# A change to a kernel

A Trainium2 kernel in raw Bass. Each change is traced through the code before it is run; then its result is given, and at the end why.

## The inputs

From the reference program:

~~~python
D_MODEL = 1024
BATCH = 1
SEQ = 256
DEPTH = 2
N_RET_HEADS = 4
RET_HEAD_DIM = 128
RET_WIDTH = N_RET_HEADS * RET_HEAD_DIM
POOL_WINDOWS = (2, 4, 8, 16)
POOL_GROUP_DIM = 128
POOL_WIDTH = len(POOL_WINDOWS) * POOL_GROUP_DIM
MIX_WIDTH = RET_WIDTH + POOL_WIDTH
IN_WIDTH = 4 * RET_WIDTH + POOL_WIDTH
CHUNK = 128
ROPE_BASE = 10000.0
CONV_WIDTH = 31
D_FF = -(-8 * D_MODEL // (3 * 256)) * 256
EPS = 1e-6
N_EVEN = (DEPTH + 1) // 2
N_ODD = DEPTH // 2
N_MIXERS = 2
CONV_WIDTH_2 = 3
HEAD_DIM = 64
N_Q_HEADS = D_MODEL // HEAD_DIM
N_KV_HEADS = 4
GROUP = N_Q_HEADS // N_KV_HEADS
WINDOW = 128
BLOCK = 128
D_FF_2 = ((8 * D_MODEL // 3 + 255) // 256) * 256
QKV_WIDTH = (N_Q_HEADS + 2 * N_KV_HEADS) * HEAD_DIM
N_CONV_LAYERS = (DEPTH + 1) // 2
N_ATTN_LAYERS = DEPTH // 2
_drawn_inputs = setup_inputs
def setup_inputs(seed=0):
    out = dict(first_inputs(seed))
    for name, value in second_inputs(seed + 1).items():
        if name != "x":
            out[name + "_2"] = value
    return out
def setup_inputs(seed=0):
    import zlib
    import numpy as np
    out = dict(_drawn_inputs(seed))
    spreads = {}
    factors = {'conv_b_pw1': 7.315,
     'conv_b_dw': 3.604,
     'conv_ln_b': 7.818,
     'conv_b_pw2': 4.713,
     'attn_q_gain_2': 5.508,
     'attn_k_gain_2': 7.588,
     'attn_sinks_2': 74.83}
    for name, (base, spread) in spreads.items():
        noise = np.random.default_rng([zlib.crc32(name.encode()), seed]).standard_normal(out[name].shape)
        drawn = base * np.exp(spread * noise) if base else spread * noise
        out[name] = __import__('jax').numpy.asarray(drawn.astype(out[name].dtype))
    for name, factor in factors.items():
        out[name] = (out[name] * factor).astype(out[name].dtype)
    return out
~~~

## The kernel

This version passes the check below. Parts that the changes do not touch are left out, as marked.

~~~python
from contextlib import ExitStack
import numpy as np
import concourse.bass as bass
from concourse import mybir
F32 = mybir.dt.float32
F32R = mybir.dt.float32r
I32 = mybir.dt.int32
ALU = mybir.AluOpType
ACT = mybir.ActivationFunctionType
AX = mybir.AxisListType
P = 128
D = 1024
T = 256
KD = D // P
FF = 2816
KF = FF // P
EPS = 1e-6
PIECE = 1024
CHUNK = 2 * PIECE
# ... lines 20 to 25 stand in the diff
N_CONF = 4
N_SHORT = 4
N_ATT = 6
COLS = {}
_at = 0
for _name, _n in (("mix_g", 16), ("inv", 1), ("sgn", 1), ("ffn_g", 16), ("fin_g", 8), ("ret_g", 4), ("pool_s", 4), ("b_pw1", 16),
                  ("w_dw", 256), ("b_dw", 8), ("ln_g", 8), ("ln_b", 8), ("b_pw2", 8), ("w_c3", 24),
                  ("mix2_g", 16), ("ffn2_g", 16), ("q_g", 1), ("k_g", 1)):
    COLS[_name] = _at
    _at += _n
NCOL = _at
FIRST_COLS = 18
C_ID, C_DEC, C_NEG, C_COR, C_MASK = 0, 128, 128 + 1024, 1536, 1600
NCONST = 1632
# ... lines 40 to 48 left out
G_QK, G_V, G_U, G_G, G_MO = 0, 64, 96, 128, 160
# ... lines 50 to 52 left out
TILES = 2944
# ... lines 54 to 56 left out
def _marks():
    at = set(range(7, TILES, 8))
    for g in G_FFN:
        at |= {g + UP_TILES + KF * (n + 1) - 1 for n in range(KD)}
    for g, n_outer in ((G_MO, N_RET), (G_PW2, N_CONF), (G_CO, N_SHORT), (G_WO, N_ATT)):
        at |= {g + 8 * n_outer + (8 - n_outer) * (j + 1) - 1 for j in range(KD)}
    return at
MARKS = _marks()
MARKED = list(np.cumsum([g in MARKS for g in range(TILES)]))
def upto(g):
    assert g in MARKS
    return int(MARKED[g])
# ... lines 69 to 91 left out
def x_done(i, k):
    return KD * i + k + 1
# ... lines 94 to 103 left out
def att_banks():
# ... lines 105 to 113 left out
    at = {key: free[n % 4] for n, key in enumerate(order)}
    before = {key: order[n - 4] if n >= 4 else None for n, key in enumerate(order)}
    return at, before
# ... lines 117 to 119 left out
        self.sem, self.n = sem, 0
# ... lines 121 to 124 left out
def model_kernel(nc, w, poolw, xT, pos, cols, rows, consts, shifts, out):
    ctx = ExitStack()
    with ctx:
        def sb(name, shape, dt=F32):
            return ctx.enter_context(nc.sbuf_tensor(name, shape, dt))
        def sem(name):
            return ctx.enter_context(nc.semaphore(name))
        raw_t = sb("raw_t", [P, RAW, CHUNK])
        hi_t = sb("hi_t", [P, RING, PIECE], F32R)
        lo_t = sb("lo_t", [P, RING, PIECE], F32R)
        h = sb("h", [P, KD, T])
        x2 = sb("x2", [P, KD, 2, T], F32R)
        f2 = sb("f2", [P, KF, 2, T], F32R)
        xh, xl, fh, fl = x2[:, :, 0, :], x2[:, :, 1, :], f2[:, :, 0, :], f2[:, :, 1, :]
        cst = sb("cst", [P, NCONST])
        col = sb("col", [P, NCOL])
        row = sb("row", [P, NROW])
        pw = sb("pw", [P, 4, P])
        one = sb("one", [P, P])
# ... lines 144 to 147 left out
        sq = sb("sq", [P, 2, T])
        dg4 = sb("dg", [P, 4, P])
        st = sb("st", [P, 6, 2])
        ssum2 = sb("ssum2", [P, T])
        gg = sb("gg", [P, KD])
# ... lines 153 to 162 stand in the diff
        s_dg, s_spread, s_rbc = sem("dg"), sem("spread"), sem("rbc")
        s_fh, s_fl = sem("fh"), sem("fl")
        dv, pl = Own(sem("dve_own")), Own(sem("pool_own"))
        def colv(name, i):
            return col[:, COLS[name] + i:COLS[name] + i + 1]
        def scratch(off, n):
            return scr[:, off:off + n]
        GAIN = {0: ("mix_g", 0), 1: ("ffn_g", 0), 2: ("mix_g", 8), 3: ("ffn_g", 8),
# ... lines 171 to 190 stand in the diff
                if 0 <= c - G_PW1 // 16 - 5 < KD:
                    send_unit(e, c - G_PW1 // 16 - 5)
                load_chunk(e, c)
            for n in range(KD):
                e.wait_ge(s_h, h_done(8, n))
                e.dma_start(out[:, n, :], h[:, n, :]).then_inc(s_out, 16)
            e.wait_ge(s_out, 16 * KD)
# ... lines 198 to 207 stand in the diff
                e.wait_ge(s_tiles, upto(8 * (p - RING) + 7))
            e.activation(hi_t[:, p % RING, :], raw_of(p), ACT.Copy).then_inc(s_hi, 1)
        def split_lo(e, p):
            if p >= RING:
                e.wait_ge(s_tiles, upto(8 * (p - RING) + 7))
# ... lines 213 to 219 stand in the diff
                hi_next[0] += 1
        def lo_to(e, c):
            while lo_next[0] < PIECES and 8 * (lo_next[0] - 3) + 3 <= c:
                split_lo(e, lo_next[0])
                lo_next[0] += 1
        def act_xh(e, i, k):
            if i:
                e.wait_ge(s_h, h_done(i, k))
            e.activation(xh[:, k, :], h[:, k, :], ACT.Copy, scale=gain(i, k)).then_inc(s_xh, 1)
        def dve_xl(e, i, k):
            e.wait_ge(s_xh, x_done(i, k))
            e.scalar_tensor_tensor(xl[:, k, :], h[:, k, :], gain(i, k), xh[:, k, :].bitcast(F32), ALU.mult,
                                   ALU.subtract).then_inc(s_xl, 1)
        def act_square(e, i, k):
            two = i == 4
            for n, (dst, by) in enumerate(((ssum, {}), (ssum2, {"scale": colv("fin_g", k)}))[:1 + two]):
                if k == 0:
                    if i and n == 0:
                        e.wait_ge(s_col_sums, i)
                    e.activation(dst[:, :], h[:, 0, :], ACT.Square, **by).then_inc(s_sq, 1)
                else:
                    add = ADD_AT[i] + (k - 1) * (1 + two) + n
                    if add >= 2:
                        e.wait_ge(s_ssum, add - 1)
                    e.activation(sq[:, add % 2, :], h[:, k, :], ACT.Square, **by).then_inc(s_sq, 1)
# ... lines 245 to 256 left out
        def piece(e, g):
            p, r = divmod(g, 8)
            return p % RING, r
        def tile(e, g, dst, k, parts, first, last, arrives=None):
            slot, r = piece(e, g)
            c = slice(r * P, (r + 1) * P)
            if r == 0:
                e.wait_ge(s_hi, g // 8 + 1)
            if arrives:
                e.wait_ge(*arrives[0])
            e.matmul(dst, hi_t[:, slot, c], parts[:, k, 0, :], start=first, stop=False, skip_group_check=True)
            if arrives:
                e.wait_ge(*arrives[1])
            e.matmul(dst, hi_t[:, slot, c], parts[:, k, 1, :], start=False, stop=False, skip_group_check=True)
            if r == 0:
                e.wait_ge(s_lo, g // 8 + 1)
            m = e.matmul(dst, lo_t[:, slot, c], parts[:, k, 0, :], start=False, stop=last, skip_group_check=True)
            if g in MARKS:
                m.then_inc(s_tiles, 1)
        def broad_run(e, g, to, ks, parts, last_k, arrives=None):
            n, at = len(to), g // 8 + 1
            if g % 8 == 0:
                e.wait_ge(s_hi, at)
            for j in range(n):
# ... lines 281 to 284 left out
                e.matmul(halves(banks[:, to[j], :]), hi_t[:, slot, r * P:(r + 1) * P], parts[:, ks[j], :, :],
                         start=ks[j] == 0, stop=False, skip_group_check=True)
            if g % 8 == 0:
                e.wait_ge(s_lo, at)
            for j in range(n):
                slot, r = piece(e, g + j)
                m = e.matmul(banks[:, to[j], 0:T], lo_t[:, slot, r * P:(r + 1) * P], parts[:, ks[j], 0, :],
                             start=False, stop=ks[j] == last_k, skip_group_check=True)
                assert j == n - 1 or g + j not in MARKS
            if g + n - 1 in MARKS:
                m.then_inc(s_tiles, 1)
        def strip(e, g, dsts, k, first, last, arrives=None):
            slot, r = piece(e, g)
            c = slice(r * P, (r + 4) * P)
            for i in range(2):
                t = slice(i * P, (i + 1) * P)
                if r == 0 and i == 0:
                    e.wait_ge(s_hi, g // 8 + 1)
                if arrives and i == 0:
                    e.wait_ge(*arrives[0])
                e.matmul(dsts[i], xh[:, k, t], hi_t[:, slot, c], start=first, stop=False, skip_group_check=True)
                if arrives and i == 0:
                    e.wait_ge(*arrives[1])
                e.matmul(dsts[i], xl[:, k, t], hi_t[:, slot, c], start=False, stop=False, skip_group_check=True)
                if r == 0 and i == 0:
                    e.wait_ge(s_lo, g // 8 + 1)
                m = e.matmul(dsts[i], xh[:, k, t], lo_t[:, slot, c], start=False, stop=last, skip_group_check=True)
            if g + 3 in MARKS:
                m.then_inc(s_tiles, 1)
        def x_of(i, k):
            return (s_xh, x_done(i, k)), (s_xl, x_done(i, k))
        def f_of(s, n):
            return (s_fh, f_done(s, n)), (s_fl, f_done(s, n))
        def plain(e, dst, lhs, rhs, start=True, stop=True):
            return e.matmul(dst, lhs, rhs, start=start, stop=stop, skip_group_check=True)
        def pe_col_sums(e, i):
            ps = banks[:, rms_bank(i), :]
            e.wait_ge(s_ssum, squares_in(i))
            for n, sums in enumerate((ssum, ssum2)[:2 if i == 4 else 1]):
                for a in range(2):
                    m = plain(e, ps[:, 2 * n + a:2 * n + a + 1], sums[:, a * P:(a + 1) * P], one[:, 0:1])
            m.then_inc(s_col_sums, 1)
        def dve_mean(e, i):
            e.wait_ge(s_col_sums, i + 1)
            m = e.tensor_scalar(st[:, 0, :], banks[:, rms_bank(i), 0:2], 1.0 / D, EPS, ALU.mult, ALU.add)
            if i == 4:
                m = e.tensor_scalar(st[:, 2, :], banks[:, rms_bank(i), 2:4], 1.0 / D, None, ALU.mult)
            m.then_inc(s_mean, 1)
        def pool_pow(e, i):
            e.wait_ge(s_mean, i + 1)
            e.tensor_tensor(st[:, 1, :], st[:, 0, :], mh[:, 0:2], ALU.pow).then_inc(s_pow, 1)
        def dve_dg(e, i):
            e.wait_ge(s_pow, i + 1)
            for n in range(4 if i == 4 else 2):
                src = st[:, 3 if i == 4 and n < 2 else 1, n % 2:n % 2 + 1]
                e.tensor_scalar(dg4[:, n, :], ident, src, None, ALU.mult).then_inc(s_dg, 1)
        def pe_spread(e, i):
            n = 4 if i == 4 else 2
            e.wait_ge(s_dg, DG_AT[i] + n)
            plain(e, banks[:, rms_bank(i), 0:n * P], one[:, :],
# ... lines 345 to 354 left out
        def pair_of(u, half):
            return banks[:, PAIRS[u % 3]:PAIRS[u % 3] + 2, half * T:(half + 1) * T]
        def pe_ffn(e, f):
            i, g0, s = 2 * f + 1, G_FFN[f], 2 * f + 1
            for k in range(KD):
                both = [PAIRS[v] + t for v in range(WIDE) for t in range(2)]
                broad_run(e, g0 + 4 * k, both, [k] * 4, x2, KD - 1, lambda k: x_of(i, k))
            for u in range(WIDE, KF):
                if u >= len(PAIRS):
                    e.wait_ge(s_up, KF * f + u - len(PAIRS) + 1)
                for t in range(2):
                    if u == 2 and t == 0:
                        pe_col_sums(e, i)
                    broad_run(e, g0 + 16 * u + 8 * t, [PAIRS[u % 3] + t] * KD, range(KD), x2, KD - 1)
# ... lines 369 to 380 left out
        def dve_ffn(e, f):
# ... lines 382 to 385 left out
            def low(u):
                e.wait_ge(s_fh, f_done(s, u))
                e.tensor_tensor(fl[:, u, :], m_ring[u % 2], fh[:, u, :].bitcast(F32), ALU.subtract).then_inc(s_fl, 1)
# ... lines 389 to 391 left out
            lo_to(e, g0 + 32)
# ... lines 393 to 396 left out
            lo_to(e, g0 + 48)
            dve_rbc(e, i)
            for u in range(KF):
                c = g0 + max(16 * (u + 1), 48)
                lo_to(e, c)
# ... lines 402 to 406 left out
                lo_to(e, c + 3)
                if u:
                    gate(u - 1)
                    lo_to(e, c + (11 if u > 1 else 3))
                    low(u - 1)
            gate(KF - 1)
            lo_to(e, g0 + UP_TILES + 19)
            low(KF - 1)
            for n in range(KD):
                c = g0 + UP_TILES + KF * (n + 1)
                lo_to(e, c)
                e.wait_ge(s_tiles, upto(c - 1))
# ... lines 419 to 422 left out
                if i + 1 < 8:
                    if n < KD - 1:
                        lo_to(e, c + 10)
                    dve_xl(e, i + 1, n)
                    if n < KD - 1:
                        lo_to(e, c + 18)
                    dve_square(e, i + 1, n)
        def act_ffn(e, f):
            i, g0, s = 2 * f + 1, G_FFN[f], 2 * f + 1
            def high(u):
                e.wait_ge(s_gated, KF * f + u + 1)
                e.activation(fh[:, u, :], m_ring[u % 2], ACT.Copy).then_inc(s_fh, 1)
            def side(u):
                e.wait_ge(s_tiles, upto(g0 + 16 * max(u, 1) + 15))
                if u >= 2:
                    e.wait_ge(s_up, KF * f + u - 1)
                e.activation(halves(b_ring[u % 2]), pair_of(u, 1), ACT.Copy).then_inc(s_side, 1)
            hi_to(e, g0 + 32)
            side(0)
            side(1)
            for u in range(KF):
                c = g0 + max(16 * (u + 1), 48)
                hi_to(e, c)
                if u >= WIDE:
                    side(u)
                hi_to(e, c + 3)
# ... lines 449 to 452 left out
                if u:
                    high(u - 1)
                    hi_to(e, c + (11 if u > 1 else 3))
            high(KF - 1)
            hi_to(e, g0 + UP_TILES + 19)
            for n in range(KD):
                c = g0 + UP_TILES + KF * (n + 1)
                hi_to(e, c)
                if i + 1 < 8:
                    act_xh(e, i + 1, n)
                    if n < KD - 1:
                        hi_to(e, c + 10)
                    act_square(e, i + 1, n)
# ... lines 466 to 473 left out
        def pe_out_blocks(e, s, g0, n_outer, order, first, last):
            for b in range(first, last):
# ... lines 476 to 480 left out
        def dve_out(e, s, g0, n_outer, bias=None):
            i = s + 1
            def parts(pair):
# ... lines 484 to 486 left out
            for pair in range(4):
                c = g0 + 8 * n_outer + (8 - n_outer) * (2 * pair + 2)
                lo_to(e, c)
                e.wait_ge(s_tiles, upto(c - 1))
# ... lines 491 to 498 left out
                if pair:
                    parts(pair - 1)
            parts(3)
        def act_out(e, s, g0, n_outer):
            i = s + 1
            for pair in range(4):
                c = g0 + 8 * n_outer + (8 - n_outer) * (2 * pair + 2)
                hi_to(e, c)
                for j in (2 * pair, 2 * pair + 1):
# ... lines 508 to 545 stand in the diff
            e.wait_ge(dv.sem, n)
            n = dv.mark(e.tensor_scalar(w1, w0, colv("inv", 0), None, ALU.mult))
            e.wait_ge(dv.sem, n)
# ... lines 549 to 560 stand in the diff
            dve_square(e, 0, 5)
            e.wait_ge(dv.sem, n)
            n = dv.mark(e.scalar_tensor_tensor(w0, w1, HALF_PI, kk, ALU.add, ALU.add))
            dve_square(e, 0, 6)
            e.wait_ge(dv.sem, n)
# ... lines 566 to 572 stand in the diff
        UPW = 16 + T
        cosr, sinr = scratch(4 * T, T), scratch(5 * T, T)
        qk = scratch(6 * T, 8 * T).rearrange("p (a b) -> p a b", a=8)
        vt = scratch(14 * T, 4 * T).rearrange("p (a b) -> p a b", a=2)
        gs = scratch(18 * T, 4 * T).rearrange("p (a b) -> p a b", a=4)
        up = scratch(22 * T, 4 * UPW).rearrange("p (a b) -> p a b", a=4)
        R0 = 22 * T + 4 * UPW
        ta = [scratch(R0 + n * 512, 512) for n in range(2)]
# ... lines 581 to 584 left out
        wide = [scratch(R1, UPW), scratch(R1 + UPW, UPW)]
        y_ap = [cos, sin, cosr, sinr]
        oT, o2 = qk[:, 0:4, :], qk[:, 4:8, :]
        gst = up[:, 0, 0:16]
        assert R1 + 4 * 384 <= SCR
        s_swap, s_qk, s_v, s_u, s_win, s_y = sem("swap"), sem("qk"), sem("v"), sem("u"), sem("win"), sem("y")
# ... lines 591 to 607 stand in the diff
                e.wait_ge(s_qk, u + 1)
                for t in range(2):
                    for k in range(KD):
                        tile(e, G_U + 16 * u + 8 * t + k, banks[:, u, t * T:(t + 1) * T], k, x2, k == 0, k == KD - 1)
            for u in range(2):
                e.wait_ge(s_qk, u + 3)
                for t in range(2):
                    for k in range(KD):
                        c = 16 * u + 8 * t + k
                        tile(e, G_G + c, banks[:, 2 + u, t * T:(t + 1) * T], k, x2, k == 0, k == KD - 1)
# ... lines 618 to 629 left out
            for half in range(2):
                ps = banks[:, 6 + half, :]
                e.wait_ge(s_pw, 16)
                e.wait_ge(s_y, 2 * half + 2)
                for a in range(2):
                    gi = 2 * half + a
# ... lines 636 to 639 left out
            for pr in range(2):
                e.wait_ge(s_oT, pr + 1)
                plain(e, banks[:, pr, :], one[:, :], oT[:, 2 * pr:2 * pr + 2, :]).then_inc(s_mu, 1)
                pe_out_blocks(e, 0, G_MO, N_RET, RET_ORDER, 4 + 8 * pr, 12 + 8 * pr)
            e.wait_ge(s_fl, f_done(0, 1))
            for hd in range(4):
                e.wait_ge(s_osq, hd // 2 + 1)
                for a in range(2):
                    m = plain(e, banks[:, 6, 2 * hd + a:2 * hd + a + 1], o2[:, hd, a * P:(a + 1) * P], one[:, 0:1])
# ... lines 649 to 651 left out
            for pr in range(2):
                e.wait_ge(s_d, pr + 1)
                plain(e, banks[:, pr, :], one[:, :], dgs[:, pr * 512:(pr + 1) * 512]).then_inc(s_gsp, 1)
            pe_out_blocks(e, 0, G_MO, N_RET, RET_ORDER, 32, 40)
            pe_out_rest(e, 0, G_MO, N_RET, RET_ORDER)
        def pe_head_scores(e, hd):
            ps = banks[:, 4 + hd, :]
            e.wait_ge(s_qk, 3 + hd // 2)
            if hd == 0:
                e.wait_ge(s_v, 2)
# ... lines 662 to 668 stand in the diff
            e.activation(cos, w0, ACT.Sin).then_inc(s_sines, 1)
# ... lines 670 to 676 stand in the diff
                e.activation(tb[u % 2][64:128], ps[0:64], ACT.Copy).then_inc(s_swap, 1)
            for u, c in zip(range(2), (156, 160)):
                hi_to(e, c)
                e.wait_ge(s_g, u + 1)
                e.activation(gs[:, 2 * u:2 * u + 2, :], halves(ta[u]), ACT.Silu).then_inc(s_gs, 1)
            for half in range(2):
                e.wait_ge(s_pp, half + 1)
                for a in range(2):
                    gi = 2 * half + a
                    e.activation(fh[:, 4 + gi, :], banks[:, 6 + half, a * T:(a + 1) * T], ACT.Copy,
                                 scale=colv("pool_s", gi)).then_inc(s_fh, 1)
            for pr in range(2):
                hi_to(e, G_MO + 4 + 8 * pr)
                e.wait_ge(s_d, pr + 1)
                e.activation(o2[:, 2 * pr:2 * pr + 2, :], oT[:, 2 * pr:2 * pr + 2, :], ACT.Square).then_inc(s_osq, 1)
            hi_to(e, G_MO + 32)
            for hd in range(4):
# ... lines 694 to 709 stand in the diff
                if u == 0:
                    e.wait_ge(dv.sem, tables)
                e.tensor_tensor(halves(ta[u % 2]), halves(ps), stretch(cosr, 1, 2), ALU.mult)
                n = dv.mark(e.tensor_tensor(halves(tb[u % 2]), halves(tb[u % 2]), stretch(sinr, 1, 2), ALU.mult))
                e.wait_ge(dv.sem, n)
                e.tensor_tensor(qk[:, 2 * u:2 * u + 2, :], halves(ta[u % 2]), halves(tb[u % 2]), ALU.add).then_inc(s_qk, 1)
            lo_to(e, 96)
            e.wait_ge(s_tiles, upto(G_V + 31))
            for a in range(2):
                e.tensor_scalar(vt[:, a, :], banks[:, 4 + a, :], st[:, 1, a:a + 1], None, ALU.mult).then_inc(s_v, 1)
            for u in range(2):
                c = G_U + 16 * (u + 1)
                lo_to(e, c)
                e.wait_ge(s_tiles, upto(c - 1))
# ... lines 724 to 726 left out
            for gi in range(4):
                e.wait_ge(s_win, gi + 1)
                e.scalar_tensor_tensor(y_ap[gi], wide[(0, 0, 1, 1)[gi]][:, 16:UPW], 1.0 / (2 << gi), up[:, gi, 16:UPW],
                                       ALU.mult, ALU.subtract).then_inc(s_y, 1)
            e.wait_ge(s_y, 4)
            for hd in range(4):
                lo_to(e, G_G + 4 + 8 * hd)
                e.wait_ge(s_scores, hd + 1)
                ps = banks[:, 4 + hd, :]
                dec = cst[:, C_DEC + T * hd:C_DEC + T * hd + T]
                e.tensor_tensor(sT[:, hd, 0:T], ps[:, 0:T], dec, ALU.mult)
                e.tensor_tensor(sT[:, hd, T:T + P], ps[:, T:T + P], dec[:, 0:P], ALU.mult).then_inc(s_sT, 1)
            for u, c in zip(range(2), (156, 160)):
                lo_to(e, c)
                e.wait_ge(s_tiles, upto(G_G + 16 * u + 15))
# ... lines 742 to 746 left out
            for half in range(2):
                e.wait_ge(s_fh, f_done(0, 2 * half + 1))
                for a in range(2):
                    gi = 2 * half + a
                    e.scalar_tensor_tensor(fl[:, 4 + gi, :], banks[:, 6 + half, a * T:(a + 1) * T], colv("pool_s", gi),
                                           fh[:, 4 + gi, :].bitcast(F32), ALU.mult, ALU.subtract).then_inc(s_fl, 1)
            for pr in range(2):
                lo_to(e, G_MO + 4 + 8 * pr)
# ... lines 755 to 757 left out
            lo_to(e, G_MO + 20)
            e.wait_ge(s_var, 1)
            e.tensor_scalar(gst[:, 0:8], banks[:, 6, 0:8], 1.0 / P, EPS, ALU.mult, ALU.add).then_inc(s_gmean, 1)
            lo_to(e, G_MO + 27)
# ... lines 762 to 765 left out
            lo_to(e, G_MO + 32)
            def low(hd):
                e.wait_ge(s_fh, f_done(0, 4 + hd))
                e.tensor_tensor(fl[:, hd, :], oT[:, hd, :], fh[:, hd, :].bitcast(F32), ALU.subtract).then_inc(s_fl, 1)
# ... lines 770 to 782 left out
        def pool_retention(e):
# ... lines 784 to 786 left out
            at = 0
            e.wait_ge(s_cst, 16)
            for gi in range(4):
                e.wait_ge(s_u, gi // 2 + 1)
                cur = up[:, gi, :]
                for s in range(gi + 1):
                    sh = 1 << s
                    low = 2 * sh - 1
                    dst = wide[at % 2]
                    if read[at % 2]:
                        e.wait_ge(s_y, read[at % 2])
                    e.wait_ge(pl.sem, pl.n)
                    pl.mark(e.tensor_tensor(dst[:, low:UPW], cur[:, low:UPW], cur[:, low - sh:UPW - sh], ALU.add))
                    read[at % 2] = 0
                    cur = dst
                    at += 1
                e.wait_ge(pl.sem, pl.n)
                e.tensor_tensor(cur[:, 16:32], cur[:, 16:32], cst[:, C_COR + 16 * gi:C_COR + 16 * gi + 16],
                                ALU.mult).then_inc(s_win, 1)
                read[(at - 1) % 2] = gi + 1
# ... lines 807 to 823 left out
        diags = [scratch(C4 + n * PIECE, PIECE).rearrange("p (a b c) -> p a b c", a=4, b=8) for n in range(NS)]
        assert C4 + NS * PIECE <= SCR
        cb = pw[:, :, :].rearrange("p a b -> p (a b)")
        shift, sum_d = ssum2[:, :], rb2[:, :]
        mask = cst[:, C_MASK:C_MASK + 32]
# ... lines 829 to 836 left out
        def c_pair(u, half):
            return banks[:, CPAIRS[u % 3]:CPAIRS[u % 3] + 2, half * T:(half + 1) * T]
# ... lines 839 to 856 left out
        def pe_conformer(e):
            for u in range(KD):
# ... lines 859 to 870 left out
                if u == 5:
                    e.wait_ge(s_dw, 2)
                    plain(e, banks[:, CONV_BANKS[1], 0:T], one[:, :], dw[:, 0, :], True, False)
                    plain(e, banks[:, CONV_BANKS[1], 0:T], one[:, :], dw[:, 1, :], False, True).then_inc(s_cpart, 1)
# ... lines 875 to 913 left out
        def act_conformer(e):
            def squares(first, n):
                if first == 0:
                    e.wait_ge(s_cen, 1)
                else:
                    e.wait_ge(s_dw, first + 1)
                if first >= NQ:
                    e.wait_ge(s_run, 2 * max(1, first - NQ))
                e.activation(dsq[:, first % NQ:first % NQ + n, :], dw[:, first:first + n, :], ACT.Square).then_inc(s_csq, 1)
            for u in range(KD):
                c = G_PW1 + 16 * (u + 1)
                hi_to(e, c)
                e.wait_ge(s_tiles, upto(c - 1))
                if u:
                    e.wait_ge(s_cup, u)
                e.activation(halves(cb), c_pair(u, 1), ACT.Copy).then_inc(s_cside, 1)
# ... lines 930 to 947 left out
            for j in range(KD):
# ... lines 949 to 956 left out
                e.activation(fh[:, j, :], dsq[:, j % NQ, :], ACT.Copy).then_inc(s_fh, 1)
        def dve_conformer(e):
# ... lines 959 to 981 left out
            def take(u):
# ... lines 983 to 986 left out
                else:
                    e.scalar_tensor_tensor(dw[:, u, :], ps, colv("b_dw", u), shift, ALU.add, ALU.subtract).then_inc(s_dw, 1)
            def gather(u, at, last=False):
                e.wait_ge(s_dw, u + 1)
                n = [e.tensor_tensor(sum_d, sum_d, dw[:, u, :], ALU.add)]
                e.wait_ge(s_csq, at)
# ... lines 993 to 1008 left out
            for u in range(2, KD):
# ... lines 1010 to 1022 left out
                if u == 5:
# ... lines 1024 to 1026 left out
                    e.tensor_tensor(dw[:, 0:2, :], dw[:, 0:2, :], stretch(shift, 1, 2), ALU.subtract).then_inc(s_cen, 1)
# ... lines 1028 to 1053 left out
            e.scalar_tensor_tensor(st[:, 0, :], st[:, 3, :], EPS, st[:, 4, :], ALU.add, ALU.subtract).then_inc(s_cmean, 1)
# ... lines 1055 to 1072 left out
        def low(e, j):
            e.wait_ge(s_fh, f_done(2, j))
            e.tensor_tensor(fl[:, j, :], dsq[:, j % NQ, :], fh[:, j, :].bitcast(F32), ALU.subtract).then_inc(s_fl, 1)
        def pool_conformer(e):
            e.wait_ge(s_fl, f_done(1, KF - 1))
            e.memset(scr[:, 0:NU * US_C], 0.0).then_inc(s_cpad, 1)
            pool_pow(e, 2)
            e.wait_ge(s_cmean, 1)
            e.tensor_tensor(st[:, 1, :], st[:, 0, :], mh[:, 0:2], ALU.pow).then_inc(s_cpow, 1)
# ... lines 1082 to 1109 left out
        def pe_short_spread(e):
            e.wait_ge(s_dg, DG_AT[4] + 4)
            plain(e, banks[:, RMS_BANK, :], one[:, :], dg4[:, :, :].rearrange("p a b -> p (a b)")).then_inc(s_spread, 1)
        def short_c(u):
            return G_CI + max(24 * (u // 2) + (16, 24)[u % 2], 48)
        def act_short(e):
            for u in range(16):
                j = u // 2
                hi_to(e, short_c(u))
                if u % 2 == 0:
# ... lines 1120 to 1122 left out
                    e.activation(sy_r[j % 2], su_r[j % 2][:, 6:6 + T], ACT.Copy, scale=colv("w_c3", j)).then_inc(s_stap, 1)
                else:
                    hi_to(e, short_c(u) + 3)
                    e.wait_ge(s_sgate, j + 1)
                    e.activation(fh[:, j, :], sc_r[j % 2], ACT.Copy).then_inc(s_fh, 1)
        def dve_short(e):
# ... lines 1129 to 1138 left out
            for u in range(16):
# ... lines 1140 to 1143 left out
                e.wait_ge(s_tiles, upto(G_CI + 24 * j + (15, 23)[u % 2]))
# ... lines 1145 to 1156 left out
                else:
# ... lines 1158 to 1164 left out
                    e.tensor_tensor(fl[:, j, :], sc_r[j % 2], fh[:, j, :].bitcast(F32), ALU.subtract).then_inc(s_fl, 1)
                    e.scalar_tensor_tensor(h[:, j, :], h[:, j, :], colv("fin_g", j), r1b, ALU.mult, ALU.mult).then_inc(s_res, 1)
            e.wait_ge(s_res, KD)
        def pool_short(e):
# ... lines 1169 to 1182 left out
            e.tensor_tensor(st[:, 1, :], st[:, 3, :], st[:, 5, :], ALU.mult).then_inc(s_pow, 1)
# ... lines 1184 to 1305 left out
        def act_q_copy(e, t, ps):
            e.wait_ge(s_tq, t + 1)
            e.activation(qT[:, 2 * t:2 * t + 2, :], halves(ps), ACT.Copy, scale=qg).then_inc(s_qT, 1)
        def act_exps(e, p):
            s, nm, den = sc[p % 3], small[p % 3][:, 0:4], small[p % 3][:, 4:8]
            e.wait_ge(s_nm, p + 1)
            for c in range(4):
                part, odd = c // 2, c % 2
# ... lines 1314 to 1316 left out
        def act_attention(e):
# ... lines 1318 to 1334 left out
            for half in range(2):
                e.wait_ge(s_tk, half + 1)
# ... lines 1337 to 1342 left out
            for p in range(8):
# ... lines 1344 to 1346 left out
                e.activation(pT[p % 2][:, 0, :], banks[:, ATT_BANK["w", p, 0], 0:384], ACT.Copy).then_inc(s_pTa, 1)
# ... lines 1348 to 1364 left out
        def dve_attention(e):
# ... lines 1366 to 1389 left out
            e.wait_ge(s_tiles, upto(G_KV + 31))
            for a, b in enumerate((6, 2)):
                e.tensor_scalar(kv[:, a, :], banks[:, b, :], st[:, 1, a:a + 1], None, ALU.mult).then_inc(s_kv, 1)
# ... lines 1393 to 1405 left out
            e.wait_ge(s_tiles, upto(G_Q1 + 31))
            q_scale(1)
            for p in range(8):
# ... lines 1409 to 1428 left out
                for odd in range(2):
                    r = slice(64 * odd, 64 * odd + 64)
                    m = e.tensor_tensor(halves(fl[r, p, :]), by_head[:, :, odd, :], halves(fh[r, p, :].bitcast(F32)),
                                        ALU.subtract)
# ... lines 1433 to 1452 left out
        def dve_divide(e, p):
# ... lines 1454 to 1457 left out
            for c in range(4):
                part, odd = c // 2, c % 2
                span = s[:, odd, 1:129] if part == 0 else s[:, odd, 129:385]
# ... lines 1461 to 1543 left out
def kernel(**inputs):
# ... lines 1545 to 1549 left out
    def tiles(w):
        k, n = w.shape
        return w.reshape(k // 128, 128, n // 128, 128).transpose(1, 2, 0, 3)
    def strips(w):
        k, n = w.shape
        return w.reshape(k // 128, 128, n // 512, 512).transpose(1, 2, 0, 3)
    def flat(t):
        return t.reshape(128, -1)
    def wide(t, n):
        return _np.concatenate([flat(t[:, 0:n].transpose(0, 2, 1, 3)), flat(t[:, n:])], axis=1)
    def outer(w, order, n):
        t = tiles(w)[:, :, list(order), :]
        return _np.concatenate([flat(t[:, :, 0:n].transpose(0, 2, 1, 3)), flat(t[:, :, n:])], axis=1)
    def mixed(*parts):
        t = _np.stack(parts, axis=2)
        return t.reshape(128, -1, *t.shape[3:])
    w_in = a["ret_w_in"][0]
    c_in = a["conv_w_in_2"][0]
    qkv = a["attn_w_qkv_2"][0]
    pw1 = a["conv_w_pw1"][0]
# ... lines 1570 to 1576 stand in the diff
    parts += ffn(a["ffn_w_gate"][1], a["ffn_w_up"][1], a["ffn_w_down"][1])
    parts += [flat(mixed(tiles(c_in[:, 0:1024]), tiles(c_in[:, 2048:3072]), tiles(c_in[:, 1024:2048]))),
              outer(a["conv_w_out_2"][0], range(8), N_SHORT)]
    parts += ffn(gu2[0][:, 0:2816], gu2[0][:, 2816:], a["ffn_w_down_2"][0])
    parts += [flat(strips(qkv[:, 0:512])), flat(strips(qkv[:, 1024:1536])), flat(strips(qkv[:, 512:1024])), outer(a["attn_w_o_2"][0], range(8), N_ATT)]
    parts += ffn(gu2[1][:, 0:2816], gu2[1][:, 2816:], a["ffn_w_down_2"][1])
    w = _np.concatenate(parts, axis=1)
    w = _np.ascontiguousarray(w.reshape(128, -1, CHUNK).transpose(1, 0, 2))
# ... lines 1585 to 1598 left out
    pos = _np.ascontiguousarray(_np.broadcast_to(a["positions"].reshape(1, 256), (128, 256)))
    xT = _np.ascontiguousarray(a["x"][0].T.reshape(8, 128, 256).transpose(1, 0, 2))
# ... lines 1601 to 1617 left out
    arrays = {"w": w, "poolw": poolw, "xT": xT, "pos": pos, "cols": cols, "rows": rows, "consts": c}
# ... lines 1619 to 1626 left out
~~~

## The check

Each version is built for the chip and then run in the instruction-level simulator with its race detector on. The run must end, and the outputs must be finite and agree with the reference within bounds. A version can fail by a data race, a semaphore race, a deadlock, NaN or inf, wrong values, a read of memory that it has not written, or a refusal by the build. The simulator fills memory that was never written with NaN and refuses most reads of bytes that still belong to an earlier tile. The race detector takes semaphore waits and drains, with what follows from them, as order. Queue order serves between TensorE's matmuls and transposes, except in the row-tile case below; on another engine it does not order a compute instruction's write after an earlier compute instruction's read, whatever the distance. It also counts as data races, when nothing orders them, two engines on one PSUM bank and 32-partition quadrant, reads included; two matmuls from different row tiles of one tiling mode into one bank and quadrant; and two Pool instructions in which different Q7 cores both read or both write the same 16 partitions, the cores being counted from each operand's start partition. A wait on an engine's compute instruction covers its earlier compute instructions. Most reads of SBUF or PSUM bytes last written under another tensor's name are refused, padding included.

## Change 1, to the kernel above

~~~diff
--- before.py
+++ after.py
@@ -20,6 +20,7 @@
 RAW = 3
 RING = 6
 SCR = 12288
+EARLY = 4
 WIDE = 2
 WARM_START = 14
 N_RET = 5
@@ -153,10 +154,11 @@
         scr = sb("scr", [P, SCR])
         banks = ctx.enter_context(nc.psum_tensor("banks", [P, 8, 512], F32))
         ident = cst[:, C_ID:C_ID + P]
-        s_first, s_raw = sem("first"), [sem(f"raw{i}") for i in range(RAW)]
-        s_x0, s_x1, s_cst, s_col0, s_col = sem("x0"), sem("x1"), sem("cst"), sem("col0"), sem("col")
+        s_first, s_raw = [sem(f"first{i}") for i in range(EARLY + 1)], [sem(f"raw{i}") for i in range(RAW)]
+        s_x, s_cst, s_col0, s_col = [sem(f"x{i}") for i in range(4)], sem("cst"), sem("col0"), sem("col")
         s_row, s_pw, s_pos, s_out = sem("row"), sem("pw"), sem("pos"), sem("out")
         s_hi, s_lo, s_tiles = sem("hi"), sem("lo"), sem("tiles")
+        s_hi_half, s_lo_half = sem("hi_half"), sem("lo_half")
         s_h, s_xh, s_xl, s_sq, s_ssum = sem("h"), sem("xh"), sem("xl"), sem("sq"), sem("ssum")
         s_one, s_mh, s_gg = sem("one"), sem("mh"), sem("gg")
         s_col_sums, s_mean, s_pow = sem("col_sums"), sem("mean"), sem("pow")
@@ -171,20 +173,24 @@
                 5: ("ffn2_g", 0), 6: ("mix2_g", 8), 7: ("ffn2_g", 8)}
         def gain(i, k):
             return gg[:, k:k + 1] if i == 4 else colv(GAIN[i][0], GAIN[i][1] + k)
+        cos, sin, w0, w1, kk = (scr[:, n * T:(n + 1) * T] for n in range(5))
+        posi = scr[:, 0:T].bitcast(I32)
         def load_chunk(e, c):
             if c >= RAW:
                 e.wait_ge(s_hi, 2 * (c - RAW) + 2)
                 e.wait_ge(s_lo, 2 * (c - RAW) + 2)
             e.dma_start(raw_t[:, c % RAW, :], w[c]).then_inc(s_raw[c % RAW], 16)
         def sync_program(e):
-            e.dma_start(h[:, 0:2, :], xT[:, 0:2, :]).then_inc(s_x0, 16)
-            e.dma_start(raw_t[:, 0, 0:PIECE], w[0, :, 0:PIECE]).then_inc(s_first, 16)
-            e.dma_start(h[:, 2:8, :], xT[:, 2:8, :]).then_inc(s_x1, 16)
-            e.dma_start(raw_t[:, 0, PIECE:CHUNK], w[0, :, PIECE:CHUNK]).then_inc(s_raw[0], 16)
+            e.dma_start(raw_t[:, 0, 0:512], w[0, :, 0:512]).then_inc(s_first[0], 16)
+            e.dma_start(raw_t[:, 0, 512:PIECE], w[0, :, 512:PIECE]).then_inc(s_first[1], 16)
+            for n in range(1, EARLY):
+                e.dma_start(h[:, 2 * n:2 * n + 2, :], xT[:, 2 * n:2 * n + 2, :]).then_inc(s_x[n], 16)
+                part = slice(n % 2 * PIECE, n % 2 * PIECE + PIECE)
+                e.dma_start(raw_t[:, n // 2, part], w[n // 2, :, part]).then_inc(s_first[n + 1], 16)
+            load_chunk(e, 2)
             e.dma_start(col[:, FIRST_COLS:NCOL], cols[:, FIRST_COLS:NCOL]).then_inc(s_col, 16)
-            load_chunk(e, 1)
+            e.dma_start(posi, pos).then_inc(s_pos, 16)
             e.dma_start(cst[:, :], consts).then_inc(s_cst, 16)
-            load_chunk(e, 2)
             e.dma_start(pw[:, :, :], poolw).then_inc(s_pw, 16)
             e.dma_start(row[:, :], rows).then_inc(s_row, 16)
             for c in range(RAW, w.shape[0]):
@@ -198,10 +204,20 @@
         def raw_of(p):
             return raw_t[:, p // 2 % RAW, (p % 2) * PIECE:(p % 2 + 1) * PIECE]
         def arrived(e, p):
-            if p == 0:
-                e.wait_ge(s_first, 16)
-            else:
-                e.wait_ge(s_raw[p // 2 % RAW], 16 * (p // 2 // RAW + 1))
+            chunk = p // 2
+            e.wait_ge(s_raw[chunk % RAW], 16 * (chunk // RAW + (1 if chunk % RAW >= EARLY // 2 else 0)))
+        def early_half(t, k):
+            return t[:, k // 2, (k % 2) * 512:(k % 2 + 1) * 512]
+        def early_raw(k):
+            c = k // 2 % 2 * PIECE + k % 2 * 512
+            return raw_t[:, k // 4, c:c + 512]
+        def early_hi(e, k):
+            e.wait_ge(s_first[max(k // 2 + 1, min(k, 1)) if k else 0], 16)
+            e.activation(early_half(hi_t, k), early_raw(k), ACT.Copy).then_inc(s_hi if k % 2 else s_hi_half, 1)
+        def early_lo(e, k):
+            e.wait_ge(s_hi if k % 2 else s_hi_half, k // 2 + 1)
+            e.tensor_tensor(early_half(lo_t, k), early_raw(k), early_half(hi_t, k).bitcast(F32),
+                            ALU.subtract).then_inc(s_lo if k % 2 else s_lo_half, 1)
         def split_hi(e, p):
             arrived(e, p)
             if p >= RING:
@@ -213,7 +229,7 @@
             e.wait_ge(s_hi, p + 1)
             e.tensor_tensor(lo_t[:, p % RING, :], raw_of(p), hi_t[:, p % RING, :].bitcast(F32),
                             ALU.subtract).then_inc(s_lo, 1)
-        hi_next, lo_next = [RING - 1], [RING - 1]
+        hi_next, lo_next = [RING], [EARLY + 1]
         def hi_to(e, c):
             while hi_next[0] < PIECES and 8 * (hi_next[0] - 4) + 3 <= c:
                 split_hi(e, hi_next[0])
@@ -508,38 +524,35 @@
                     act_xh(e, i, j)
                 for j in (2 * pair, 2 * pair + 1):
                     act_square(e, i, j)
-        cos, sin, w0, w1, kk = (scr[:, n * T:(n + 1) * T] for n in range(5))
-        posi = scr[:, 0:T].bitcast(I32)
         s_angle, s_sines = sem("angle"), sem("sines")
         def pe_start(e):
             e.wait_ge(s_one, 1)
             for _ in range(WARM_START):
                 plain(e, banks[:, RMS_BANK, 0:P], one[:, :], one[:, :])
         def act_start(e):
+            e.dma_start(h[:, 0:2, :], xT[:, 0:2, :]).then_inc(s_x[0], 16)
             e.dma_start(col[:, 0:FIRST_COLS], cols[:, 0:FIRST_COLS]).then_inc(s_col0, 16)
-            e.dma_start(posi, pos).then_inc(s_pos, 16)
+            e.wait_ge(s_one, 1)
+            e.activation(st[:, 5, 0:1], one[:, 0:1], ACT.Copy)
             for k in range(KD):
                 if k == 0:
-                    e.wait_ge(s_x0, 16)
                     e.wait_ge(s_col0, 16)
-                if k == 2:
-                    e.wait_ge(s_x1, 16)
+                if k % 2 == 0:
+                    e.wait_ge(s_x[k // 2], 16)
                 act_xh(e, 0, k)
-                if k in (1, 7):
-                    split_hi(e, k // 4)
-            for p in range(2, RING - 1):
-                if p == RING - 2:
-                    for k in range(KD):
-                        act_square(e, 0, k)
+                early_hi(e, k)
+            for p in range(EARLY, RING):
                 split_hi(e, p)
+            for k in range(KD):
+                act_square(e, 0, k)
             e.wait_ge(s_col, 16)
             e.wait_ge(s_gg, 1)
         def dve_start(e):
             e.memset(one[:, :], 1.0).then_inc(s_one, 1)
             for k in range(KD):
                 dve_xl(e, 0, k)
-                if k in (1, 7):
-                    split_lo(e, k // 4)
+                early_lo(e, k)
+            split_lo(e, EARLY)
             e.wait_ge(s_pos, 16)
             n = dv.mark(e.tensor_copy(w0, posi))
             e.wait_ge(s_col0, 16)
@@ -549,12 +562,12 @@
             n = dv.mark(e.tensor_scalar(kk, w1, float(1 / TWO_PI), MAGIC, ALU.mult, ALU.add))
             e.wait_ge(dv.sem, n)
             n = dv.mark(e.tensor_scalar(kk, kk, MAGIC, None, ALU.subtract))
-            split_lo(e, 2)
-            split_lo(e, 3)
+            lo_to(e, 19)
             for k, c in zip(range(4), (P1, P2, P3, P4)):
                 dve_square(e, 0, k)
                 e.wait_ge(dv.sem, n)
                 n = dv.mark(e.scalar_tensor_tensor(w1, kk, -c, w1, ALU.mult, ALU.add))
+            lo_to(e, 27)
             dve_square(e, 0, 4)
             e.wait_ge(dv.sem, n)
             n = dv.mark(e.tensor_scalar(kk, w1, HALF_PI, float(-TWO_PI), ALU.is_gt, ALU.mult))
@@ -566,7 +579,7 @@
             e.tensor_scalar(w1, w1, PI_IN, -PI_IN, ALU.min, ALU.max).then_inc(s_angle, 1)
             dve_square(e, 0, 7)
             e.tensor_scalar(w0, w0, PI_IN, -PI_IN, ALU.min, ALU.max).then_inc(s_angle, 1)
-            split_lo(e, 4)
+            lo_to(e, 35)
             e.wait_ge(s_col, 16)
             e.tensor_tensor(gg[:, :], col[:, COLS["fin_g"]:COLS["fin_g"] + KD],
                             col[:, COLS["mix2_g"]:COLS["mix2_g"] + KD], ALU.mult).then_inc(s_gg, 1)
@@ -591,17 +604,37 @@
         s_scores, s_sT, s_g, s_gs, s_pv, s_oT = sem("scores"), sem("sT"), sem("g"), sem("gs"), sem("pv"), sem("oT")
         s_pp, s_mu, s_d, s_osq, s_var = sem("pp"), sem("mu"), sem("d"), sem("osq"), sem("var")
         s_gmean, s_gpow, s_dgs, s_gsp, s_o = sem("gmean"), sem("gpow"), sem("dgs"), sem("gsp"), sem("o")
+        def pe_first_tiles(e, k):
+            half, at = k % 2, k // 2 + 1
+            dsts = [banks[:, v, t * T:(t + 1) * T] for v in range(2) for t in range(2)]
+            cols_of = [slice((4 * half + j) * P, (4 * half + j + 1) * P) for j in range(4)]
+            e.wait_ge(s_hi if half else s_hi_half, at)
+            e.wait_ge(s_xh, x_done(0, k))
+            for j in range(4):
+                e.matmul(dsts[j], hi_t[:, k // 2, cols_of[j]], x2[:, k, 0, :], start=k == 0 and j % 2 == 0, stop=False,
+                         skip_group_check=True)
+            e.wait_ge(s_xl, x_done(0, k))
+            for j in range(4):
+                e.matmul(dsts[j], hi_t[:, k // 2, cols_of[j]], x2[:, k, 1, :], start=False, stop=False,
+                         skip_group_check=True)
+            e.wait_ge(s_lo if half else s_lo_half, at)
+            for j in range(4):
+                m = e.matmul(dsts[j], lo_t[:, k // 2, cols_of[j]], x2[:, k, 0, :], start=False, stop=k == KD - 1,
+                             skip_group_check=True)
+            if half:
+                m.then_inc(s_tiles, 1)
         def pe_retention(e):
-            for u in range(4):
+            for k in range(KD):
+                pe_first_tiles(e, k)
+            for u in range(2, 4):
                 for t in range(2):
                     for k in range(KD):
                         c = 16 * u + 8 * t + k
-                        if c == 34:
+                        if c == 48:
                             pe_col_sums(e, 0)
-                        if c == 46:
+                        if c == 60:
                             pe_spread(e, 0)
-                        tile(e, G_QK + c, banks[:, u, t * T:(t + 1) * T], k, x2, k == 0, k == KD - 1,
-                             x_of(0, k) if c < KD else None)
+                        tile(e, G_QK + c, banks[:, u, t * T:(t + 1) * T], k, x2, k == 0, k == KD - 1)
             for k in range(KD):
                 strip(e, G_V + 4 * k, (banks[:, 4, :], banks[:, 5, :]), k, k == 0, k == KD - 1)
             for u in range(2):
@@ -662,7 +695,6 @@
             plain(e, ps[:, 0:T], qk[:, 4 + hd, 0:P], qk[:, hd, :])
             plain(e, ps[:, T:T + P], qk[:, 4 + hd, P:T], qk[:, hd, P:T]).then_inc(s_scores, 1)
         def act_retention(e):
-            hi_to(e, 27)
             hi_to(e, 35)
             e.wait_ge(s_angle, 2)
             e.activation(sin, w1, ACT.Sin, scale=colv("sgn", 0))
@@ -670,7 +702,7 @@
             for u, c in zip(range(4), (51, 59, 67, 75)):
                 hi_to(e, c)
                 ps = banks[:, u, :]
-                e.wait_ge(s_tiles, upto(16 * u + 15))
+                e.wait_ge(s_tiles, upto(16 * max(u, 1) + 15))
                 if u >= 2:
                     e.wait_ge(s_qk, u - 1)
                 e.activation(tb[u % 2][0:64], ps[64:128], ACT.Copy)
@@ -694,16 +726,16 @@
                 e.wait_ge(s_o, hd + 1)
                 e.activation(fh[:, hd, :], oT[:, hd, :], ACT.Copy).then_inc(s_fh, 1)
         def dve_retention(e):
-            lo_to(e, 34)
+            lo_to(e, 48)
             dve_mean(e, 0)
             e.wait_ge(s_cst, 16)
             dve_dg(e, 0)
-            lo_to(e, 46)
+            lo_to(e, 60)
             dve_rbc(e, 0)
             e.wait_ge(s_sines, 1)
             e.tensor_tensor(cosr, cos, rbc[:, :], ALU.mult)
             tables = dv.mark(e.tensor_tensor(sinr, sin, rbc[:, :], ALU.mult))
-            for u, c in zip(range(4), (51, 59, 67, 75)):
+            for u, c in zip(range(4), (63, 67, 71, 75)):
                 lo_to(e, c)
                 ps = banks[:, u, :]
                 e.wait_ge(s_swap, u + 1)
@@ -1570,7 +1602,7 @@
     gu2 = a["ffn_w_gate_up_2"]
     def ffn(gate, up, down):
         return [wide(mixed(tiles(gate), tiles(up)), 2 * WIDE), flat(tiles(down))]
-    parts = [flat(tiles(w_in[:, 0:1024])), flat(strips(w_in[:, 1024:1536])), flat(tiles(w_in[:, 2048:2560])),
+    parts = [wide(tiles(w_in[:, 0:1024]), 4), flat(strips(w_in[:, 1024:1536])), flat(tiles(w_in[:, 2048:2560])),
              flat(tiles(w_in[:, 1536:2048])), outer(a["mix_w_out"][0], (4, 5, 6, 7, 0, 1, 2, 3), N_RET)]
     parts += ffn(a["ffn_w_gate"][0], a["ffn_w_up"][0], a["ffn_w_down"][0])
     parts += [flat(mixed(tiles(pw1[:, 0:1024]), tiles(pw1[:, 1024:2048]))), outer(a["conv_w_pw2"][0], range(8), N_CONF)]
~~~

### Trace

1. Hunks in order.
- `EARLY = 4` is added.
- `s_first` becomes five semaphores, `s_x` four; `s_hi_half` and `s_lo_half` are new.
- `sync_program` is rewritten: piece 0 arrives as two halves, pieces 1 to 3 whole, then chunk 2; `posi` moves to this queue. `cos` to `kk` and `posi` are defined earlier.
- `arrived` counts `s_raw` anew; `early_half`, `early_raw`, `early_hi` and `early_lo` are new.
- `hi_next` goes from 5 to 6, `lo_next` from 5 to `EARLY + 1` = 5.
- `act_start`: loads `h[:, 0:2]`, makes a dummy copy into `st[:, 5, 0:1]`, runs the early halves, splits 4 and 5, then does all squares.
- `dve_start`: early halves, `split_lo(e, EARLY)`, then `lo_to` 19, 27 and 35 in place of fixed splits.
- `pe_first_tiles` is new on banks 0 and 1; `pe_retention` starts its tile loop at u = 2.
- `act_retention` and `dve_retention` thresholds move.
- Host: the first weight part uses `wide(..., 4)`.

2. Loads. Does each early half wait for its own DMA? The index `max(k // 2 + 1, min(k, 1)) if k else 0` gives 0, 1, 2, 2, 3, 3, 4, 4 for k = 0 to 7. The DMAs put piece 0's halves on `s_first[0]` and `[1]`, and n = 1, 2, 3 on `[2]`, `[3]`, `[4]`, into chunk 0 upper, chunk 1 lower, chunk 1 upper. `early_raw` gives chunk `k // 4` at column `k // 2 % 2 * PIECE + k % 2 * 512`. For k = 5 that is chunk 1, column 512, inside piece 2, covered by `s_first[3]`. Each semaphore has one DMA, as the Trainium skill's DMA page advises for transfers in flight. This closes.

3. `s_raw` counts. Chunks 0 and 1 no longer touch `s_raw`. Chunk 2: slot 2, `2 >= 2`, wait 16; it is that slot's first increment. Chunk 3: slot 0, wait `16 * (1 + 0)` = 16, its first increment. Chunk 5: slot 2, wait 32, its second. The counts agree. Reloading slot 0 for chunk 3 waits for `s_hi` and `s_lo` at 2, which are k = 3's increments; both engines then have finished pieces 0 and 1, given that a wait on an engine's compute instruction covers its earlier compute instructions.

4. Half semaphores. Even k raises `s_hi_half`, odd k raises `s_hi`, so `s_hi` reads 1, 2, 3, 4 after k = 1, 3, 5, 7. `early_lo` waits for `k // 2 + 1` on the matching one. Splits 4 and 5 on ScalarE then bring `s_hi` to 6. Each has a single incrementing engine. This closes.

5. First tiles. For k, half = k % 2, the four tiles are columns 0 to 3 at depth k, and piece k // 2 holds two depths of four tiles. On the host, `t[:, 0:n].transpose(0, 2, 1, 3)` puts the four column tiles of one depth next to each other, provided the axes are (partition, column, depth, inner), which is what `tiles` yields up to the order of its first axes: its transpose (1, 2, 0, 3) gives exactly that. The flags: `start` holds for k = 0 and j = 0, 2, once per bank. The Trainium skill's PSUM page says `first_mm` clears the bank's bits and a write onto a clear bit overwrites, so j = 1, 3 overwrite at first and add later. `s_tiles` rises at k = 1, 3, 5, 7, four times for marks 7, 15, 23, 31. This closes.

6. The dummy copy writes `st[:, 5, 0:1]` after `s_one`, reading the memset column. Its source is written and ordered. No early printed line uses row 5. `posi` on the sync queue has `wait_ge(s_pos, 16)` before its read.

7. Split schedule on VectorE. Which pieces do the new `lo_to` calls reach? The test is `8 * (lo_next[0] - 3) + 3 <= c`, starting at piece 5.
- `lo_to(e, 19)`: piece 5 gives 19, taken; piece 6 gives 27, not taken.
- `lo_to(e, 27)`: piece 6 gives 27, taken.
- `lo_to(e, 35)`: piece 7 gives 35, taken.
So `dve_start` executes `split_lo(e, 6)` between `dve_square(e, 0, 3)` and `dve_square(e, 0, 4)`. It waits `e.wait_ge(s_tiles, upto(8 * (p - RING) + 7))`, that is 1, which PE gives after k = 1, and `e.wait_ge(s_hi, p + 1)`, that is 7.

8. Who brings `s_hi` to 7? `act_start` produces 4 from the early halves and two from `for p in range(EARLY, RING)`, so 6. Piece 6 is the next for `hi_to`, and its first call is `hi_to(e, 35)` in `act_retention`. Before it stand the squares and, at the end of `act_start`, `e.wait_ge(s_gg, 1)`.

9. Who raises `s_gg`? The tensor_tensor into `gg` ending `.then_inc(s_gg, 1)`, at the end of `dve_start`, after `lo_to(e, 35)` and so after `split_lo(e, 6)`. VectorE waits for `s_hi` 7, which only ScalarE gives after `s_gg`; ScalarE waits for `s_gg`, which VectorE gives after `s_hi` 7. Could another engine break it? Piece splits into `hi_t` are ScalarE's in every printed line, and the only printed increment of `s_gg` is this one.

10. A second link in the same cycle: the squares now precede nothing but follow split 5. `act_square` for k = 7 has add = 6 (taking `ADD_AT[0]` as 0) and waits for `s_ssum` at 5. VectorE has issued only squares 0 to 3 before `lo_to(e, 27)`, so ScalarE probably stops even earlier, at a square. The body of `dve_square` is left out, but step 9 does not depend on it.

11. Did the former order avoid this? There `dve_start` split only pieces up to 4, all of which `act_start` had split before the `s_gg` wait. Here pieces 6 and 7 are asked for in `dve_start`, while `act_start` goes only to 5. The two lists differ by two pieces, and no slack closes the gap.

12. Remaining places. `dve_retention` using `lo_to(e, 48)` and PE's `c == 48` agree in position, since the mean is computed after the column sums. `16 * max(u, 1) + 15` gives mark 31 for u = 0 and 1, matching the joint finish of banks 0 and 1. None of this is reached on ScalarE or VectorE.

13. The cycle of step 9 is certain on every schedule, as both queues run in order. The earlier accesses traced show no race before it. PE can go on through the early tiles, then stops for later pieces or sums. The forecast is a hang: VectorE at `s_hi >= 7` inside `dve_start`, ScalarE in `act_start` at a square or at `s_gg`.

Verdict before the run: it deadlocks (chance of passing: 3 in 100).

### Result

The version deadlocked.

~~~text
DeadlockException: Deadlock detected!
simulate(): machine quiescent with 44 timeline(s) still parked — deadlock:
  core 0 I-3217: parked on SemWait { wait: SyncWait { sync_type: semaphore, id: 119, ant_name: Some("hi"), wait_mode: sem_ge_imm, wait_value: Some(7), wait_reg: None }, receive_overhead_ns: 7 }
  core 0 I-6392: parked on SemWait { wait: SyncWait { sync_type: semaphore, id: 128, ant_name: Some("ssum"), wait_mode: sem_ge_imm, wait_value: Some(7), wait_reg: None }, receive_overhead_ns: 29 }
~~~

## Trying a fix

Steps 7 to 9 found this: `hi` >= 7 is VectorE's wait in `split_lo(e, 6)`. `ssum` >= 7 is likely PE's `pe_col_sums`. `hi_to(e, 27)`, pieces 6 and 7, must precede ScalarE's squares; this keeps VectorE's new split schedule.

~~~diff
--- before.py
+++ after.py
@@ -544,4 +544,5 @@
             for p in range(EARLY, RING):
                 split_hi(e, p)
+            hi_to(e, 27)
             for k in range(KD):
                 act_square(e, 0, k)
~~~

Pieces 6 and 7 need only chunk 3 and `s_tiles` at 1 and 2. These follow from the early halves and the first tiles, with no square involved, so `s_hi` reaches 8 before the squares. `hi_to(e, 35)` later adds piece 8, which `lo_to(e, 48)` needs. The printed thresholds after it close too. The risk is a race or a second wait in left-out code that the hang hid. Chance of passing: 90 in 100.

The patched version passed the check.

The run confirms that ordering the splits of pieces 6 and 7 ahead of the squares ends the deadlock; the patched version was not run on a chip. It cures the fault and keeps VectorE's schedule. "must precede ScalarE's squares" is too strong: piece 7 only has to precede `e.wait_ge(s_gg, 1)`, and piece 6 likely only square 6, so a later call could serve. The squares now wait for chunk 3 and early tiles.

## Why change 1 failed

In-order queues that wait on each other need every awaited increment to be issued before its producer waits on the consumer's later work. The rule comes from the code. Before the change, `dve_start` asked for no piece that `act_start` did not split before its wait for `s_gg`. A chip would hang too (not run); the Trainium skill's page on debugging hangs lists unsatisfiable waits as a cause.

The trace in hindsight. The forecast was right, and steps 7 to 9 decided it. Step 10 is false in "the squares now precede nothing": in `act_start` they precede `e.wait_ge(s_gg, 1)`, and they precede `hi_to(e, 35)`. Its stop at a square rested on the left-out `dve_square` and an assumed `ADD_AT[0]`.

The message settles VectorE's wait. It also makes it likely that PE stopped at the sums, which step 13 had left open against later pieces. ScalarE's exact stop is not in the printed message. The patched version keeps the `s_gg` wait but makes both awaited splits before it, so the cycle is gone.

To carry over. When fixed splits become threshold loops such as `lo_to`, list the pieces each call takes and check that the producer's queue makes each one before any wait that depends on the consumer's later instructions.
